# A change to a kernel

A Trainium2 kernel in raw Bass. Each change is traced through the code before it is run; then its result is given, and at the end why.

## The inputs

From the reference program:

~~~python
D_MODEL = 1024
BATCH = 1
SEQ = 512
DEPTH = 2
N_MIXERS = 2
N_POOL_GROUPS = 4
POOL_GROUP = D_MODEL // N_POOL_GROUPS
POOL_WINDOWS = (2, 4, 8, 16)
N_HEADS = 16
QK_NOPE = 64
QK_ROPE = 32
V_HEAD = 64
Q_LORA = D_MODEL // 4
KV_LORA = D_MODEL // 8
ROPE_THETA = 10000.0
D_FF = 11 * D_MODEL // 4
Q_BLOCK = 128
EPS = 1e-6
N_MOD = 9
N_POOL_LAYERS = (DEPTH + 1) // 2
N_MLA_LAYERS = DEPTH // 2
ATTN_SCALE = (QK_NOPE + QK_ROPE) ** -0.5
HEAD_DIM = 64
SB_HEADS = 8
SB_WIDTH = SB_HEADS * HEAD_DIM
NSA_HEADS = 8
NSA_KV_HEADS = 2
NSA_GROUP = NSA_HEADS // NSA_KV_HEADS
NSA_WIDTH = NSA_HEADS * HEAD_DIM
NSA_KV_WIDTH = NSA_KV_HEADS * HEAD_DIM
NSA_BRANCHES = 3
CMP_LEN = 32
CMP_STRIDE = 16
CMP_HIDDEN = 256
SEL_BLOCK = 64
SEL_TOP_N = 8
WINDOW = 512
NORM_EPS = 1e-6
FORCED_BONUS = 1e4
NEG_INF = -1e30
N_IN = 4 * SB_WIDTH + NSA_WIDTH + 6 * NSA_KV_WIDTH + NSA_BRANCHES * NSA_HEADS + NSA_WIDTH + 2 * D_MODEL
_drawn_inputs = setup_inputs
def setup_inputs(seed=0):
    out = dict(first_inputs(seed))
    for name, value in second_inputs(seed + 1).items():
        if name != "x":
            out[name + "_2"] = value
    return out
def setup_inputs(seed=0):
    import zlib
    import numpy as np
    out = dict(_drawn_inputs(seed))
    spreads = {}
    factors = {'pool_b': 3.956,
     'mla_q_norm': 6.183,
     'norm_g_2': 8.0,
     'q_norm_g_2': 8.0,
     'k_norm_g_2': 8.0,
     'cmp_pe_2': 8.0,
     'cmp_b1_2': 8.0}
    for name, (base, spread) in spreads.items():
        noise = np.random.default_rng([zlib.crc32(name.encode()), seed]).standard_normal(out[name].shape)
        drawn = base * np.exp(spread * noise) if base else spread * noise
        out[name] = __import__('jax').numpy.asarray(drawn.astype(out[name].dtype))
    for name, factor in factors.items():
        out[name] = (out[name] * factor).astype(out[name].dtype)
    return out
~~~

## The kernel

This version passes the check below. Parts that the changes do not touch are left out, as marked.

~~~python
from contextlib import ExitStack
import numpy as np
import concourse.bass as bass
from concourse import mybir
ALU = mybir.AluOpType
ACT = mybir.ActivationFunctionType
AXX = mybir.AxisListType.X
F32 = mybir.dt.float32
F32R = mybir.dt.float32r
I32 = mybir.dt.int32
P = 128
D = 1024
S = 512
NC = D // P
FF = 2816
NF = FF // P
UNIT = NC * P
RAW, RING, LEAD = 2, 4, 2
PAIRS = (NF - 2) // 2
# ... lines 20 to 41 left out
    def give(self, instruction, label):
        self.given += 1
        assert self.values[label] == self.given, (label, self.values[label], self.given)
        instruction.then_inc(self.sem, 1)
# ... lines 46 to 56 left out
        self.engine, self.sem, self.n = engine, sem, 0
# ... lines 58 to 81 left out
def kernel_program(nc, stream, ada, xT, params, consts, constsr, pool_band, mla_rope, rope_cst,
                   pos, w2, held, out, NU):
    col = param_columns()
    with ExitStack() as ctx:
# ... lines 86 to 107 left out
        par = at("par", [P, col.n])
        mod_base = top[0]
        mod = at("mod", [P, 18, NC])
        acol = at("acol", [P, NC])
        bcol = at("bcol", [P, NC])
        silu_c = at("silu_c", [P, NC])
# ... lines 114 to 139 left out
        ada_in_t = nc.alloc_sbuf_tensor_at("ada_in_t", [P, 8, D], F32, offset=region)
        ada_in_a = nc.alloc_sbuf_tensor_at("ada_in_a", [P, 4, D], F32, offset=a_base)
        ada_in_end = nc.alloc_sbuf_tensor_at("ada_in_end", [P, 2, D], F32, offset=a_base + 16 * 4 * S)
        ada_raw = at("ada_raw", [P, 2, D])
        silu_row = at("silu_row", [P, D])
        def first_block(c, which):
            n = 2 * c + which
            return (ada_in_t[:, n] if n < 8 else ada_in_a[:, n - 8] if n < 12 else
                    ada_in_end[:, n - 12] if n < 14 else ada_raw[:, n - 14])
# ... lines 149 to 175 left out
        z_hi = at("z_hi", [P, 4, D], F32R)
        z_lo = at("z_lo", [P, 4, D], F32R)
# ... lines 178 to 182 left out
        psum = ctx.enter_context(nc.psum_tensor("psum", [P, 8, S], F32))
# ... lines 184 to 188 left out
        c_loaded, small_loaded = sem("c_loaded"), sem("small_loaded")
# ... lines 190 to 192 left out
        shift_sums, columns_made, shift_by_dve = sem("shift_sums"), sem("columns_made"), sem("shift_by_dve")
        mod_biased = sem("mod_biased")
        row_spread, row_ready, mod_blocks = sem("row_spread"), sem("row_ready"), sem("mod_blocks")
# ... lines 196 to 219 left out
        value = Signal(sem("values"))
# ... lines 221 to 259 left out
        FFNS = ("ffn0", "ffn1", "ffn2", "ffn3")
# ... lines 261 to 289 left out
        def plan_ffn(L):
# ... lines 291 to 300 left out
            for q in range(2):
                value.plan((L, "silu", q))
# ... lines 303 to 315 left out
            for j in range(PAIRS):
# ... lines 317 to 324 left out
                value.plan((L, j, 1), (L, j, 2))
# ... lines 326 to 370 left out
        def split_hi(act, u):
# ... lines 372 to 377 left out
            act.activation(w_hi[:, u % RING], tile, ACT.Copy,
# ... lines 379 to 421 left out
        def dense_first(pe, L, u, g, units, lag=0):
# ... lines 423 to 454 left out
        def preload(act, function):
            if Preload.count:
                act.wait_ge(preloaded, Preload.count)
            act.activation(warm[:], eps[:, 0:1], function).then_inc(preloaded, 1)
            Preload.count += 1
        WIDE = 64
        def column_sums(pe, squares, b, place, first=False):
            for t in range(4):
                at_ = (4 * place + t) * WIDE
                mm = pe.matmul(psum[:, b, at_:at_ + WIDE], squares[:, t * P:(t + 1) * P], ones[:, 0:WIDE],
                               start=(first and t == 0), stop=True, skip_group_check=True)
            return mm
        def sum_columns(b, place):
            return psum[:, b, 4 * place * WIDE:4 * (place + 1) * WIDE:WIDE]
        def keep_busy(pe, b, count):
            for _ in range(count):
                pe.matmul(psum[:, b, 0:P], ident[:], ones[:], start=True, stop=True, skip_group_check=True)
        def spread_pe(pe, label, row, b):
            pe.wait_ge(inverses.sem, inverses.at(label))
            for t in range(4):
                mm = pe.matmul(psum[:, b, t * P:(t + 1) * P], stat[:, row, t:t + 1].broadcast_to((P, P)),
                               ident[:], start=(t == 0), stop=(t == 3), skip_group_check=True)
            spread.give(mm, label)
        def first_squares_act(act):
            for c in range(NC):
# ... lines 480 to 489 stand in the diff
            dve.wait_ge(sq_ready.sem, sq_ready.at(("ffn0", "pre", 0)))
            for c in range(1, NC):
                dve.wait_ge(sq_ready.sem, sq_ready.at(("ffn0", "pre", c)))
                op = dve.tensor_tensor(total, total, square_tiles[c], ALU.add)
                if c < NC - 1:
                    order.step(op)
                else:
                    x_squares.give(op, ("ffn0", "pre"))
        def full_root_act(act, L):
            act.wait_ge(sums.sem, sums.at((L, "pre", NC - 1)))
            roots.give(act.activation(stat[:, 3], sum_columns(4, 0), ACT.Sqrt, bias=eps[:, 0:1]), (L, "pre"))
        def full_pe(pe, L):
            pe.wait_ge(x_squares.sem, x_squares.at((L, "pre")))
            sums.give(column_sums(pe, square_tiles[0], 4, 0, first=True), (L, "pre", NC - 1))
        def gathered_pe(pe, L):
            for part, c in enumerate((NC - 2, NC - 1)):
                pe.wait_ge(x_squares.sem, x_squares.at((L, "pre", c)))
                sums.give(column_sums(pe, sq[:, part], 4, 0, first=(part == 0)), (L, "pre", c))
        def gather_dve(dve, order, L, c):
            def square(to):
                return dve.scalar_tensor_tensor(out=to, in0=X[:, c], scalar=1.0 / D, in1=X[:, c],
# ... lines 511 to 530 left out
        def pre_act(act, L, shift=None, between=None):
            for c in range(NC):
                act.wait_ge(scaled.sem, scaled.at((L, c)))
                if shift is None:
                    op = act.activation(h_hi[:, c], tb[:, c % 2], ACT.Copy)
                else:
                    op = act.activation(h_hi[:, c], tb[:, c % 2], ACT.Identity, bias=mod[:, shift, c:c + 1])
                part_hi.give(op, (L, c))
                if L in FFNS:
                    full.give(act.activation(h_full[:, c], tb[:, c % 2], ACT.Identity, bias=mod[:, shift, c:c + 1]),
# ... lines 541 to 550 left out
        def low_dve(dve, L, c, shift):
# ... lines 552 to 554 left out
            else:
                op = dve.scalar_tensor_tensor(out=h_lo[:, c], in0=tb[:, c % 2], scalar=mod[:, shift, c:c + 1],
                                              in1=h_hi[:, c].bitcast(F32), op0=ALU.add, op1=ALU.subtract)
            h_ready.give(op, (L, c))
        def column_dve(dve, own_order, to, gains, index, weight=1.0):
            dve.wait_ge(mod_biased, index - 1)
            own_order.step(dve.scalar_tensor_tensor(out=to[:], in0=mod[:, index], scalar=1.0, in1=gains,
# ... lines 562 to 564 left out
        def pre_dve(dve, L, columns, shift=None):
# ... lines 566 to 571 left out
        def post_chunk_act(act, L, n, g, y, scale=1.0 / 32, bias=0.0):
# ... lines 573 to 593 left out
        def post_chunk_dve(dve, own_order, L, n, g, y):
# ... lines 595 to 600 left out
            if L == "pool":
                b = col.at["pool_b"] + n
                op = dve.tensor_scalar(y(n), bank(g + n), par[:, b:b + 1], pool_col[:, 0, n:n + 1],
# ... lines 604 to 610 left out
            product = dve.scalar_tensor_tensor(out=rstd[:] if n == 0 else tb[:, 1], in0=X[:, n], scalar=2.0 / D,
# ... lines 612 to 685 left out
                own_order.link(dve.tensor_tensor(ta[:, c % 2], y(c), psum[:, 6], ALU.mult))
                moved[c] = own_order.n
            move(0)
            for c in range(NC):
                dve.wait_ge(own_order.sem, moved[c])
                x_ready.give(dve.tensor_tensor(X[:, c], X[:, c], ta[:, c % 2], ALU.add), (L, c))
                if c == 0:
                    dve.wait_ge(spread.sem, spread.at((F, "s")))
                else:
                    low_dve(dve, after, c - 1, shift)
                dve.wait_ge(x_ready.sem, x_ready.at((L, c)))
                scale_dve(dve, after, c, columns)
                if c + 1 < NC:
                    if c >= 1:
                        dve.wait_ge(x_ready.sem, x_ready.at((L, c - 1)))
                    move(c + 1)
            low_dve(dve, after, NC - 1, shift)
        def row_pe(pe):
            pe.wait_ge(value.sem, value.at("silu_c"))
            for k in range(NC):
# ... lines 706 to 715 stand in the diff
            g = col.at["norm_g"] + c
            act.wait_ge(mod_blocks, c + 1)
            act.activation(acol[:, c:c + 1], mod[:, 1, c:c + 1], ACT.Identity, scale=par[:, g:g + 1],
                           bias=par[:, g:g + 1]).then_inc(columns_made, 1)
            made = c + 1 + sum(e < c for e in SHIFT_BY_PE)
# ... lines 721 to 727 stand in the diff
                act.wait_ge(shift_by_dve, c - sum(e < c for e in SHIFT_BY_PE) + 1)
            act.wait_ge(columns_made, made)
        def first_chunk_act(act, c):
            act.wait_ge(scaled.sem, scaled.at(("ffn0", c)))
            part_hi.give(act.activation(h_hi[:, c], h_full[:, c], ACT.Identity, scale=acol[:, c:c + 1],
                                        bias=mod[:, 0, c:c + 1]), ("ffn0", c))
            full.give(act.activation(h_full[:, c], h_full[:, c], ACT.Identity, scale=acol[:, c:c + 1],
                                     bias=mod[:, 0, c:c + 1]), ("ffn0", c))
        def dot_dve(dve, row, j, n):
# ... lines 737 to 745 stand in the diff
        def first_scale_dve(dve, c):
            scaled.give(dve.tensor_tensor(h_full[:, c], X[:, c], psum[:, 5], ALU.mult), ("ffn0", c))
        def first_low_dve(dve, c):
            dve.wait_ge(part_hi.sem, part_hi.at(("ffn0", c)))
            dve.wait_ge(full.sem, full.at(("ffn0", c)))
            h_ready.give(dve.tensor_tensor(h_lo[:, c], h_full[:, c], h_hi[:, c].bitcast(F32), ALU.subtract), ("ffn0", c))
        def first_chunks_dve(dve, u0):
            dve.wait_ge(spread.sem, spread.at(("ffn0", "pre")))
            first_scale_dve(dve, 0)
            split_lo(dve, u0)
            split_lo(dve, u0 + 1)
# ... lines 757 to 763 stand in the diff
                first_low_dve(dve, c - 1)
                if c == 2:
                    split_lo(dve, u0 + 3)
            combine_u_dve(dve, "ffn0")
            first_low_dve(dve, NC - 1)
        def ada_block_dve(dve, t):
            j, n = divmod(t, NC)
            dve.wait_ge(ada_loaded[t % 2], 16 * ((t - 2 * NC) // 2 + 1))
            row, b = ada_raw[:, t % 2], col.at["ada_b"] + NC * j
            dve.scalar_tensor_tensor(out=row, in0=row, scalar=1.0, in1=silu_row[:], op0=ALU.mult, op1=ALU.mult,
                                     accum_out=mod[:, j, n:n + 1]).then_inc(mod_blocks, 1)
            if n == NC - 1:
                dve.wait_ge(mod_blocks, NC * j)
                dve.tensor_tensor(mod[:, j], mod[:, j], par[:, b:b + NC], ALU.add).then_inc(mod_biased, 1)
        def gains(layer, sub):
            g = col.at["norm_g"] + 48 * layer + 16 * sub
            return lambda k: par[:, g + 8 * k:g + 8 * k + 8]
        POST = {"ffn0": (gains(0, 0), 2, 0.5, "pool"), "pool": (gains(0, 1), 5, 1.0, "ffn1"),
                "ffn1": (gains(0, 2), 8, 0.5, "ffn2"), "ffn2": (gains(1, 0), 11, 0.5, "mla"),
                "mla": (gains(1, 1), 14, 1.0, "ffn3"), "ffn3": (gains(1, 2), 17, 0.5, ("hy", 0))}
        PRE = {"pool": (gains(0, 1), 3), "ffn1": (gains(0, 2), 6), "ffn2": (gains(1, 0), 9),
               "mla": (gains(1, 1), 12), "ffn3": (gains(1, 2), 15)}
        def ahead(L):
            after = POST[L][3]
            return None if after == "pool" else own[after, "u"] + LEAD
        def post_columns(dve, own_order, L):
            own_gains, gate, weight, after = POST[L]
            column_dve(dve, own_order, bcol, own_gains(1), gate, weight)
            if L not in FFNS:
                next_columns(dve, own_order, L)
        def next_columns(dve, own_order, L):
            after = POST[L][3]
            if after in PRE:
                next_gains, shift = PRE[after]
                column_dve(dve, own_order, acol, next_gains(0), shift + 1)
        def follow(dve, own_order, L, y):
            after = POST[L][3]
            if after in PRE:
                post_dve(dve, own_order, L, y, after, acol, PRE[after][1])
            else:
# ... lines 804 to 823 stand in the diff
            return [tile[:, 2 * k + odd, HALF * second:HALF * second + HALF] for k in range(4)]
        def moving_h(odd, second):
            return list(zip(halves_of(h_hi, odd, second), halves_of(h_lo, odd, second)))
        def moving_t(x):
            return [(t_hi[:, x, k], t_lo[:, x, k]) for k in range(4)]
        def kept(name):
            return {"p1": std[:], "p5": rstd[:], "u2": sq[:, 0], "u3": sq[:, 1]}[name]
        def two(tile):
            return tile.rearrange("p (a n) -> p a n", a=2)
        def pair_pe(pe, L, j):
            u = own[L, j]
            of_a, of_b, of_c = pair_banks(j)
            def product(r, b, moving, first):
                pe.wait_ge(lo_ready, u + r + 1)
                for half in range(2):
                    mm = three_passes(pe, psum[:, b, HALF * half:HALF * half + HALF],
                                      unit_blocks(u + r, range(4 * half, 4 * half + 4)), moving,
                                      first=(first and half == 0), skip=True)
                prod.give(mm, ("u", u + r))
            def bank_free(name):
# ... lines 844 to 856 left out
            product(2, of_b, moving_t(T2), False)
            bank_free("g1")
            product(3, of_a, moving_h(1, 0), True)
            pe.wait_ge(snap.sem, snap.at((L, j, "u2")))
            if j == 0:
                pe.wait_ge(combined_lo.sem, combined_lo.at((L, T3)))
            product(4, of_b, moving_t(T3), False)
            product(5, of_c, moving_h(1, 1), False)
            pe.wait_ge(snap.sem, snap.at((L, j, "u3")))
            if j == 0:
                pe.wait_ge(combined_lo.sem, combined_lo.at((L, T4)))
            product(6, of_b, moving_t(T4), False)
        def first_chunks_pe(pe, L, u0, g0):
            late = {2: (0, 1), 3: (2,), 4: (3,), 5: (4,), 6: (5,), 7: (6, 7)}
            def chunk(m, c):
                if c == 0:
                    pe.wait_ge(lo_ready, u0 + m + 1)
                    free_bank(pe, g0 + m)
                mm = three_passes(pe, bank(g0 + m), unit_blocks(u0 + m, [c]), chunks_of(h_hi, h_lo, [c]),
                                  first=(c == 0), last=(c == NC - 1), skip=True)
# ... lines 877 to 884 stand in the diff
                for m in range(2, 4):
                    for late_c in late.get(c, ()):
                        chunk(m, late_c)
                if c < 2:
                    keep_busy(pe, 7, 6)
        def ffn_pe(pe, L):
            u0, g0 = own[L, "u"], own[L, "g"]
            if L == "ffn0":
                row_pe(pe)
                pe.wait_ge(small_loaded, 32)
                keep_busy(pe, 7, 12)
# ... lines 896 to 902 stand in the diff
            else:
                dense_first(pe, L, u0, g0, 4)
            for j in range(PAIRS):
                pair_pe(pe, L, j)
            u1, g1 = own[L, "down"], own[L, "gd"]
            for k in range(24):
                n, m = divmod(k, 3)
                ks = range(8 * m, min(8 * m + 8, NF))
                pe.wait_ge(lo_ready, u1 + k + 1)
                if n == 0:
                    pe.wait_ge(a_ready.sem, a_ready.at((L, ks[-1] // 2)))
                if m == 0:
                    free_bank(pe, g1 + n)
                    if n == 1:
                        pe.wait_ge(joined.sem, joined.at((L, PAIRS - 1, "m1")))
                    if n >= 4:
                        pe.wait_ge(sq_ready.sem, sq_ready.at((L, "post")) + 2 * (n - 4) + 1)
                mm = three_passes(pe, bank(g1 + n), unit_blocks(u1 + k, range(len(ks))),
                                  [(a_block_hi(q), a_lo[:, q]) for q in ks], first=(m == 0), last=(m == 2))
                prod.give(mm, ("u", u1 + k))
            post_pe(pe, L)
        def keep_act(act, L, j, name, r, until):
# ... lines 925 to 928 left out
            snap.give(act.activation(kept(name), psum[:, b], ACT.Copy), (L, j, name))
        def gate_act(act, L, j, side):
            act.wait_ge(joined.sem, joined.at((L, j, ("g1", "g2")[side])))
            value.give(act.activation(ta[:, side], ta[:, side], ACT.Silu), (L, j, side + 1))
        A_HI_AFTER = (0, 0, 0, 0, 1, 1, 2, 2, 4, 4, 6)
        def a_hi_act(act, L, i):
            act.wait_ge(prod.sem, prod.at(("u", own[L, PAIRS - 1] + A_HI_AFTER[i])))
# ... lines 936 to 939 left out
            a_hi_ready.give(act.activation(a_two_hi(i), a_two(i), ACT.Copy, scale=-1.0 if i else 1.0), (L, i))
# ... lines 941 to 945 left out
        def pair_act(act, L, j):
            u, final = own[L, j], j == PAIRS - 1
# ... lines 948 to 958 left out
            if final:
                a_hi_act(act, L, 2)
                a_hi_act(act, L, 3)
            split_hi(act, u + 7)
            if final:
                a_hi_act(act, L, 4)
            keep_act(act, L, j, "u3", 4, "m2")
            split_hi(act, u + 8)
            gate_act(act, L, j, 0)
            if final:
                a_hi_act(act, L, 5)
            split_hi(act, u + 9)
            gate_act(act, L, j, 1)
            if final:
                a_hi_act(act, L, 6)
                a_hi_act(act, L, 7)
        def combine_hi_act(act, L, x):
            act.wait_ge(combined.sem, combined.at((L, x)))
            combined_hi.give(act.activation(t_hi[:, x], t_sum[:, x], ACT.Copy), (L, x))
# ... lines 978 to 989 stand in the diff
            combine_hi_act(act, L, U)
            for q in range(2):
                split_hi(act, u0 + 4 + q)
                combine_hi_act(act, L, (T2, T3)[q])
                act.wait_ge(prod.sem, prod.at(("g", g0 + 2 * q)))
                value.give(act.activation(ta[:, q], bank(g0 + 2 * q), ACT.Silu), (L, "silu", q))
            split_hi(act, u0 + 6)
            combine_hi_act(act, L, T4)
            for j in range(PAIRS):
                pair_act(act, L, j)
            u1, g1 = own[L, "down"], own[L, "gd"]
            preload(act, ACT.Sqrt)
            for k in range(24):
                if k:
                    split_hi(act, u1 + k + LEAD)
                if k < 3:
                    a_hi_act(act, L, 8 + k)
                if k % 3 == 2:
                    post_chunk_act(act, L, k // 3, g1, y_ffn)
# ... lines 1009 to 1011 left out
        def sum_1_dve(dve, L, j):
            if j < PAIRS:
# ... lines 1014 to 1016 left out
        def sum_2_dve(dve, L, j):
            if j < PAIRS:
# ... lines 1019 to 1031 left out
        def products_dve(dve, L, j):
            q = 2 + 2 * j
            dve.wait_ge(value.sem, value.at((L, j, 2)))
# ... lines 1035 to 1038 left out
        def pair_dve(dve, L, j):
            u, final = own[L, j], j == PAIRS - 1
# ... lines 1041 to 1092 left out
        def plain_dve(dve, L, q):
            g = own[L, "g"] + 2 * q
            dve.wait_ge(value.sem, value.at((L, "silu", q)))
            dve.wait_ge(prod.sem, prod.at(("g", g + 1)))
            evac.give(dve.tensor_tensor(a[:, q], ta[:, q], bank(g + 1), ALU.mult), ("g", g))
        def ffn_dve(dve, own_order, L, gains, mods):
# ... lines 1099 to 1110 left out
            if ADA[L]:
                ada_blocks_dve(dve, L, 0, FIRST_ROWS[L])
            for j in range(PAIRS):
                pair_dve(dve, L, j)
            u1, g1 = own[L, "down"], own[L, "gd"]
            products_dve(dve, L, PAIRS - 1)
# ... lines 1117 to 1119 left out
            for k in range(24):
# ... lines 1121 to 1125 left out
                if k == 23 and L == "ffn1":
                    sum_1_dve(dve, "ffn2", 0)
                if k == 21:
                    next_columns(dve, own_order, L)
                if k % 3 == 2:
                    post_chunk_dve(dve, own_order, L, k // 3, g1, y_ffn)
            follow(dve, own_order, L, y_ffn)
        def add_weights(pool, L, j):
            if j < PAIRS:
                pool.wait_ge(*own[L, j, "a21"])
                pool.wait_ge(summed.sem, summed.at((L, j, 1)))
                pool.dma_start(xr[:, 0], stream[home[L, j, "a11"][2]], accum_op=ALU.add).then_inc(added, 16)
        def ada_piece(pool, t):
            if t == 2 * NC:
                pool.wait_ge(shift_by_dve, NC - len(SHIFT_BY_PE))
            else:
                pool.wait_ge(mod_blocks, t - 1 - NC)
            pool.dma_start(ada_raw[:, t % 2], ada[t]).then_inc(ada_loaded[t % 2], 16)
        def ffn_pool(pool, L):
            add_weights(pool, L, 0)
            t = ADA[L][0] * NC + (0 if L == "ffn0" else 2) if ADA[L] else 18 * NC
            if ADA[L]:
                for _ in range(FIRST_ROWS[L] + (2 if L == "ffn0" else 0)):
# ... lines 1149 to 1155 stand in the diff
                add_weights(pool, L, j + 1)
            if ADA[L]:
                for t in range(t, min((ADA[L][-1] + 1) * NC + 2, 18 * NC)):
                    ada_piece(pool, t)
        def ffn_sp(sp, L):
            u = own[L, "u"]
            if L != "ffn0":
                fetch(sp, u)
                fetch(sp, u + 1)
            if L == "ffn3":
                fetch(sp, u + 2)
                fetch(sp, u + 3)
                sp.wait_ge(prod.sem, prod.at(("u", u - 1)))
            for name in ("a21", "a22", "last"):
                fetch(sp, (L, 0, name))
            if L not in ("ffn0", "ffn3"):
                fetch(sp, u + 2)
                fetch(sp, u + 3)
            for j in range(PAIRS):
                fetch(sp, (L, j, "a11"))
# ... lines 1176 to 1223 left out
        def pool_act(act, L, before):
# ... lines 1225 to 1228 left out
            for n in range(8):
                if n == 4:
                    act.wait_ge(stage_loaded, 16)
                    part_hi.give(act.activation(band_hi[:], band[:], ACT.Copy), (L, "band"))
# ... lines 1233 to 1241 left out
        def pool_dve(dve, own_order, L):
# ... lines 1243 to 1251 left out
            own_order.link(dve.tensor_tensor(pool_col[:, 0], bcol[:], par[:, scale:scale + NC], ALU.mult))
            own_order.step(dve.tensor_scalar(pool_col[:, 1], par[:, scale:scale + NC], 1.0 / 32, None, ALU.mult))
            scaled.give(dve.tensor_tensor(pool_col[:, 2], pool_col[:, 1], par[:, b:b + NC], ALU.mult), (L, "columns"))
# ... lines 1255 to 1264 left out
            sum_1_dve(dve, "ffn1", 0)
# ... lines 1266 to 1327 left out
        def softmax_act(act, L, A, extra):
            last = 4 * A["tasks"]
            def hi(k):
# ... lines 1331 to 1336 left out
                turned_hi.give(act.activation(
                    A["place"](0, t, rows, n, i),
                    psum[0:rows, 6 + k % 2, 0:n * P].rearrange("p (a n) -> p a n", n=P), ACT.Copy), (L, k))
# ... lines 1340 to 1404 left out
        def evac_split_act(act, g, hi, factor=1.0):
            act.wait_ge(prod.sem, prod.at(("g", g)))
            evac_hi.give(act.activation(hi, bank(g), ACT.Copy, scale=factor), g)
# ... lines 1408 to 1548 left out
        def mla_extra(L):
# ... lines 1550 to 1569 left out
            def high(act, kind, p):
# ... lines 1571 to 1573 left out
                if kind == "v":
# ... lines 1575 to 1577 left out
                    evac_hi.give(act.activation(vt_hi[:, p % 2, :, 0:3:2, :], values_view(g), ACT.Copy), g)
                elif kind == "pv":
                    evac_split_act(act, g, on_hi[:, p])
                else:
                    act.wait_ge(prod.sem, prod.at(("g", g)))
                    for side, (rows, slot, hi, _) in enumerate(heads(kind, p)):
                        op = act.activation(hi[rows, slot], bank(g)[rows], ACT.Copy,
# ... lines 1585 to 1696 left out
        def split_value_act(act, label, src, hi, factor=1.0):
            act.wait_ge(scaled.sem, scaled.at(label))
            part_hi.give(act.activation(hi, src, ACT.Copy, scale=factor), label)
# ... lines 1700 to 1702 left out
        def mla_act(act, order, L):
            u, g = own[L, "u"], own[L, "g"]
            def zeros(c):
                tile = (qt_hi, qt_lo, kt_hi, kt_lo)[c // 2]
                rows, first = ((slice(96, 128), 0), (slice(0, 32), 1))[c % 2]
                act.activation(tile[rows, first:4:2], ones[rows, 0:1].unsqueeze(2).broadcast_to((32, 2, S)), ACT.Copy, scale=0.0)
            pre_act(act, L, 12, between=zeros)
            for tile in (vt_hi, vt_lo):
                op = act.activation(tile[:, :, :, 1, :].rearrange("p a b n -> p (a b) n"),
                                    ones[:, 0:1].unsqueeze(2).broadcast_to((P, 8, 64)), ACT.Copy, scale=0.0)
# ... lines 1713 to 1727 left out
            for rows, first in ((slice(64, 96), 0), (slice(32, 64), 1)):
                op = act.activation(kt_hi[rows, first:4:2], tb[rows, 1:2].broadcast_to((32, 2, S)), ACT.Copy)
# ... lines 1730 to 1741 left out
        def out_act(act, L, u, g, y):
            preload(act, ACT.Sqrt)
# ... lines 1744 to 1752 left out
        def mla_dve(dve, order, L):
# ... lines 1754 to 1764 left out
            for c in range(2):
                scaled.give(dve.scalar_tensor_tensor(out=ta[:, c], in0=lat[:, c], scalar=par[:, qn + c:qn + c + 1],
                                                     in1=psum[:, 6], op0=ALU.mult, op1=ALU.mult), (L, "cq", c))
            dve.wait_ge(spread.sem, spread.at((L, "nkv")))
            scaled.give(dve.scalar_tensor_tensor(out=tb[:, 0], in0=lat[:, 2], scalar=par[:, kn:kn + 1],
# ... lines 1770 to 1942 left out
        def plan_hybrid(l):
# ... lines 1944 to 1961 left out
            for c in range(4):
                plan_unit(cur.g)
                evac.plan(("g", group()))
                value.plan((L, "za", c))
# ... lines 1966 to 2033 left out
            value.plan((L, "trig", 0), (L, "trig", 1), (L, "zb", 0), (L, "zb", 3), (L, "hid", 0), (L, "gates"),
# ... lines 2035 to 2220 left out
        def sb_out_act(act, L, p):
            act.wait_ge(evac.sem, evac.at(("g", own[L, "sbg", p])))
            part_hi.give(act.activation(ya_hi[:, p], rstd[:], ACT.Copy), (L, "ya", p))
        def sb_dve(dve, order, L):
# ... lines 2225 to 2250 left out
            def out(p, phase):
                g = own[L, "sbg", p]
                if phase == 0:
# ... lines 2254 to 2256 left out
                    dve.wait_ge(value.sem, value.at((L, "za", p)))
# ... lines 2258 to 2342 left out
        def merge_act(act, L, k):
            for f in merge_ends(k - 1):
# ... lines 2345 to 2348 left out
                if kind == "ga":
                    if i >= 2:
                        act.wait_ge(filled.sem, filled.at((L, MERGE.index(("a", i - 2, unit - i % 2 - 1)))))
# ... lines 2352 to 2370 left out
        def merge_dve(dve, L, k):
            for f in merge_ends(k - 1):
                kind, i, unit = MERGE[f]
                if kind == "a":
                    dve.wait_ge(prod.sem, prod.at(("f", L, f)))
                    dve.wait_ge(gated.sem, gated.at((L, MERGE.index(("ga", i, unit - 2 + i % 2)))))
# ... lines 2377 to 2385 left out
        def nsa_extra(L):
            def copy_low_act(act, x):
# ... lines 2388 to 2391 left out
                evac_hi.give(act.activation(low_part[HALVES[x % 2], 0], sparse_out(x)[HALVES[1 - x % 2]], ACT.Copy), g)
# ... lines 2393 to 2398 left out
            def gate_dve(dve, c):
                dve.wait_ge(evac.sem, evac.at(("g", own[L, "ng", 2 * c + 1])))
                dve.wait_ge(value.sem, value.at((L, "zb", c)))
                scaled.give(dve.tensor_tensor(rstd[:], rstd[:], zb[:, c], ALU.mult), (L, "yz", c))
            def gated_high_act(act, c):
                act.wait_ge(scaled.sem, scaled.at((L, "yz", c)))
                part_hi.give(act.activation(nq_hi[:, c], rstd[:], ACT.Copy), (L, "yb", c))
# ... lines 2406 to 2446 left out
        def item_gain(l, n):
# ... lines 2448 to 2450 left out
            return par[:, c:c + 1]
        def item_act(act, l, n):
# ... lines 2453 to 2457 left out
            sq_ready.give(act.activation(item(n)[0], bank(g), ACT.Copy, scale=item_gain(l, n)), (L, "n", n))
# ... lines 2459 to 2479 left out
        def inverses_act(act, L):
            act.wait_ge(rstd_ready.sem, rstd_ready.at((L, "n")))
            part_hi.give(act.activation(inv_hi[0:2 * ITEMS], rstd[0:2 * ITEMS], ACT.Copy), (L, "inv"))
# ... lines 2483 to 2503 left out
        def item_hi_act(act, L, n):
            act.wait_ge(scaled.sem, scaled.at((L, "rot", n)))
            for rows, side in SIDES:
                if n < 4:
                    op = act.activation((nq_first, nq_second)[side][rows, n], item_scaled(n)[rows], ACT.Copy)
                    continue
                for half in (rows, OTHER[side]):
                    op = act.activation(keys_hi[half, side, n - 4], item_scaled(n)[rows], ACT.Copy)
# ... lines 2512 to 2560 left out
        def key_hi_act(act, L):
            act.wait_ge(scaled.sem, scaled.at((L, "rot", 6)))
            for rows, side in SIDES:
                op = act.activation(kc_hi[rows, side], tb[rows, 1, KEY["turned"]], ACT.Copy)
# ... lines 2565 to 2573 left out
        def hybrid_pe(pe, l):
# ... lines 2575 to 2615 left out
            def compressed(kv):
                to = g + G_W[kv]
                pe.wait_ge(value.sem, value.at((L, "hid", kv)))
# ... lines 2619 to 2697 left out
        def hybrid_act(act, order, l, before):
# ... lines 2699 to 2712 left out
            for c in range(8):
                split_hi(act, u + c + RING)
                if l == 0 and c == 1:
                    act.wait_ge(stage_loaded, own[L, "loaded0"])
                    part_hi.give(act.activation(crr[:], cload[:], ACT.Copy), "crr")
# ... lines 2718 to 2723 left out
                for rows, side in SIDES:
                    op = act.activation(sb_keys(c - 4)[0][rows, side], bank(g + c)[rows], ACT.Copy)
                evac_hi.give(op, g + c)
            for c in range(4):
                split_hi(act, u + 8 + c + RING)
                act.wait_ge(evac.sem, evac.at(("g", g + 8 + c)))
                value.give(act.activation(za[:, c], za[:, c], ACT.Silu), (L, "za", c))
# ... lines 2731 to 2733 left out
            for t in range(4):
                act.wait_ge(prod.sem, prod.at(("g", g + 12 + t)))
                evac_hi.give(act.activation(
                    va_hi[:, t, :, 0:3:2, :], bank(g + 12 + t).rearrange("p (a b n) -> p a b n", a=4, b=2),
                    ACT.Copy), g + 12 + t)
# ... lines 2739 to 2745 left out
            def trig(k):
                act.wait_ge(scaled.sem, scaled.at((L, "angle", k)))
                value.give(act.activation((rsin, rcos)[k][:], flat((tb, sq)[k], TAB), ACT.Sin), (L, "trig", k))
            def gate_hidden(n):
                act.wait_ge(evac.sem, evac.at(("g", g + G_Z[n])))
                value.give(act.activation(zb[:, ZB[n]], zb[:, ZB[n]], ACT.Silu), (L, "zb", ZB[n]))
            def hidden_silu(kv):
                b1 = col.at["cmp_b1"] + 4 * l + 2 * kv
                act.wait_ge(evac.sem, evac.at(("g", g + G_T[kv])))
                act.activation(hid[:, 0], hid[:, 0], ACT.Silu, bias=par[:, b1:b1 + 1])
                value.give(act.activation(hid[:, 1], hid[:, 1], ACT.Silu, bias=par[:, b1 + 1:b1 + 2]),
# ... lines 2757 to 2759 left out
            part_hi.give(act.activation(pick[0:2 * ITEMS].rearrange("p (a b) -> p a b", b=64),
                                        ident[0:2 * ITEMS, 0:2 * ITEMS].unsqueeze(2).broadcast_to((2 * ITEMS, 2 * ITEMS, 64)),
                                        ACT.Copy), (L, "pick"))
# ... lines 2763 to 2765 left out
            act.wait_ge(value.sem, value.at((L, "trig", 1)))
# ... lines 2767 to 2799 left out
            for t in range(4):
                act.wait_ge(prod.sem, prod.at(("g", g + G_N + t)))
                evac_hi.give(act.activation(
                    nv[:, t, :, 0:4:3, :],
                    bank(g + G_N + t)[:, 0:256].rearrange("p (a b n) -> p a b n", a=2, b=2), ACT.Copy), g + G_N + t)
# ... lines 2805 to 2809 left out
            value.give(act.activation(gt[:], gt[:], ACT.Sigmoid), (L, "gates"))
# ... lines 2811 to 2820 left out
            evac_hi.give(act.activation(vc[0:NCMP, 0:4:3, :],
                                        bank(g + G_W[1])[0:NCMP, 0:P].rearrange("p (a n) -> p a n", a=2),
                                        ACT.Copy), g + G_W[1])
# ... lines 2824 to 2831 left out
            preload(act, ACT.Sqrt)
            for n in range(NC):
                split_hi(act, u + n + LEAD)
        def tables_dve(dve, order, L):
# ... lines 2836 to 2859 left out
            dve.wait_ge(value.sem, value.at((L, "trig", 1)))
            order.step(dve.tensor_scalar(rsin[:], rsin[:], rc[:, 1:2], None, ALU.mult))
        def hybrid_dve(dve, order, l):
# ... lines 2863 to 2865 left out
            if l == 1:
                full_dve(dve, L)
                pre_dve(dve, L, par[:, ng:ng + 8])
# ... lines 2869 to 2909 left out
            order.link(dve.tensor_scalar(qgain[:], par[:, c:c + 1], 0.125, None, ALU.mult))
# ... lines 2911 to 2921 left out
            for kv in range(2):
                pe_col = col.at["cmp_pe"] + 32 * l + 16 * kv
                dve.wait_ge(evac.sem, evac.at(("g", g + kv)))
                for side in range(2):
                    for a in range(2):
                        blocks_of = zk[:, kv, side].rearrange("p (j b) -> p b j", b=8)[:, :, a:a + 31]
                        dst = f_sum[kv][:].rearrange("p (q s j) -> p q s j", q=16, s=2)[:, 8 * a:8 * a + 8, side]
                        op = dve.tensor_tensor(dst, blocks_of,
                                               par[:, pe_col + 8 * a:pe_col + 8 * a + 8].unsqueeze(2).broadcast_to((P, 8, 31)),
# ... lines 2931 to 2978 left out
            dve.wait_ge(value.sem, value.at((L, "gates")))
# ... lines 2980 to 3025 left out
        value.plan("silu_c")
        plan_ffn("ffn0")
        plan_pool("pool")
        plan_ffn("ffn1")
        plan_ffn("ffn2")
# ... lines 3031 to 3041 left out
        def _(sp):
# ... lines 3043 to 3046 left out
            sp.dma_start(par[:, NC:], params[:, NC:]).then_inc(small_loaded, 16)
            for c in range(NC):
                for which in (1, 0):
                    sp.dma_start(first_block(c, which), ada[NC * which + c]).then_inc(first_loaded[c][which], 16)
# ... lines 3051 to 3054 left out
            for u in range(own["pool", "u"], own["ffn1", "u"]):
                fetch(sp, u)
            ffn_sp(sp, "ffn1")
            ffn_sp(sp, "ffn2")
# ... lines 3059 to 3070 left out
        def _(pool):
            ffn_pool(pool, "ffn0")
            add_squares_gpsimd(pool, "pool")
            ffn_pool(pool, "ffn1")
            ffn_pool(pool, "ffn2")
# ... lines 3076 to 3078 left out
                by_dve = own[("hy", l), "u"] + RING
                if l:
                    lows_gpsimd(pool, first, by_dve)
                merge_units = own[("hy", l), "uf"] + LEAD
                lows_gpsimd(pool, by_dve + DVE_LOWS, merge_units)
                first = merge_units + MERGE_UNITS
            lows_gpsimd(pool, first, own["units"])
        @block.tensor
        def _(pe):
            pe.wait_ge(c_loaded, 32)
            ffn_pe(pe, "ffn0")
            pool_pe(pe, "pool")
            ffn_pe(pe, "ffn1")
            ffn_pe(pe, "ffn2")
            mla_pe(pe, "mla")
            ffn_pe(pe, "ffn3")
            hybrid_pe(pe, 0)
            hybrid_pe(pe, 1)
        @block.scalar
        def _(act):
# ... lines 3099 to 3106 stand in the diff
            split_hi(act, 1)
            ffn_act(act, "ffn0", 0)
            pool_act(act, "pool", "ffn0")
            ffn_act(act, "ffn1", 6)
            ffn_act(act, "ffn2", 9)
            mla_act(act, order, "mla")
            ffn_act(act, "ffn3", 15)
            hybrid_act(act, order, 0, "ffn3")
            hybrid_act(act, order, 1, ("hy", 0))
        @block.vector
        def _(dve):
            order = Chain(dve, dve_own)
            for g in range(4):
                evac.give(dve.memset(eps[:, 2 * g:2 * g + 2], EPS), ("g", g))
# ... lines 3121 to 3128 stand in the diff
            ffn_dve(dve, order, "ffn2", gains(1, 0), 9)
            mla_dve(dve, order, "mla")
            ffn_dve(dve, order, "ffn3", gains(1, 2), 15)
            hybrid_dve(dve, order, 0)
            hybrid_dve(dve, order, 1)
def mla_units(units, blocks, w_in, w_uq, w_uk, w_uv, w_o):
    f = np.float32
    rotary = np.tile(w_in[:, 384:416], (1, 4))
    latents = blocks(np.concatenate([w_in[:, :384], rotary], 1))
    nope = w_uq[:, :, :64].reshape(256, 1024)
    turning = [4 * r + h for r in range(4) for h in (3, 1, 0, 2)]
    rope = w_uq[:, turning, 64:].reshape(256, 512)
    queries = units(blocks(nope))
    keys = units(w_uk.reshape(P, 8, P).transpose(1, 0, 2))
    values = w_uv.reshape(1, P, UNIT)
    return [units(latents), units(blocks(rope)), queries[:1], keys, values, queries[1:],
            units(blocks(w_o))]
def hybrid_units(units, blocks, w_in, cmp_w1, w_up_a, w_up_b, w_out):
    f = np.float32
    names = ("sb_q", "sb_k", "sb_v", "sb_z", "n_q", "n_kc", "n_vc", "n_ks", "n_vs", "n_kw", "n_vw",
             "n_gate", "n_z", "gate_a", "gate_b")
    widths = (512, 512, 512, 512, 512, 128, 128, 128, 128, 128, 128, 24, 512, D, D)
# ... lines 3151 to 3217 left out
def kernel(x, c, ada_w, ada_b, norm_g, ffn_w_in, ffn_w_out, pool_w, pool_b, pool_scale, mla_w_in,
# ... lines 3219 to 3238 left out
        first = units(np.stack([gate, up], 1)[:2])
        pairs = [units(np.concatenate([m[q, half::2], m[q + 1, half::2]]))
                 for q in range(2, NF, 2) for m in (gate, up) for half in range(2)]
        down = blocks(w_out)
        second = np.concatenate([units(down[n]) for n in range(NC)])
        return [first, *pairs, second]
    def pool_units():
        w = a_(pool_w)[0]
        return [w.reshape(2, 4, P, 2 * P).transpose(0, 2, 1, 3).reshape(2, P, UNIT)]
    stages = ffn_units(0, 0) + pool_units() + ffn_units(0, 1) + ffn_units(1, 0)
    stages += mla_units(units, blocks, *(a_(v)[0] for v in (mla_w_in, mla_w_uq, mla_w_uk, mla_w_uv, mla_w_o)))
    stages += ffn_units(1, 1)
    for layer in range(2):
        stages += hybrid_units(units, blocks, *(a_(v)[layer] for v in (w_in_2, cmp_w1_2, w_up_a_2, w_up_b_2, w_out_2)))
    stream = np.concatenate(stages)
    def columns(v):
        return a_(v).reshape(-1, P).T
    doubled = lambda v: np.concatenate([v, v], -1)
    params = np.concatenate([
        columns(c), columns(ada_b), columns(norm_g), columns(pool_b), columns(pool_scale),
# ... lines 3259 to 3265 stand in the diff
    inputs = {"stream": stream, "ada": ada, "xT": xT, "params": params}
    inputs.update(tables)
    inputs["pos"] = np.broadcast_to(a_(positions_2), (P, S))
    w2 = a_(cmp_w2_2).reshape(2, 2, 2, P, 64)
    gap = np.zeros((2, 2, P, 64), f)
    inputs["w2"] = np.concatenate([gap, w2[:, 0], gap, w2[:, 1]], -1).transpose(0, 2, 1, 3)
    nc = bacc.Bacc("TRN2", target_bir_lowering=False, num_devices=1)
    arrays, aps = {}, {}
    for name, v in inputs.items():
        arrays[name + "_in"] = np.ascontiguousarray(v)
        aps[name] = nc.dram_tensor(name + "_in", v.shape, mybir.dt.from_np(v.dtype),
                                   kind="ExternalInput").ap()
    out = nc.dram_tensor("out_x", (P, NC, S), F32, kind="ExternalOutput").ap()
    held = nc.dram_tensor("x_held", (P, NC, S), F32, kind="Internal").ap()
    kernel_program(nc, held=held, out=out, NU=len(stream), **aps)
    r = run_bass_kernel_spmd(nc, [arrays], core_ids=[0])
    return r.results[0]["out_x"].transpose(2, 1, 0).reshape(1, S, D)
~~~

## The check

Each version is built for the chip and then run in the instruction-level simulator with its race detector on. The run must end, and the outputs must be finite and agree with the reference within bounds. A version can fail by a data race, a semaphore race, a deadlock, NaN or inf, wrong values, a read of memory that it has not written, or a refusal by the build. The simulator fills memory that was never written with NaN and refuses most reads of bytes that still belong to an earlier tile. The race detector takes semaphore waits and drains, with what follows from them, as order. Queue order serves between TensorE's matmuls and transposes, except in the row-tile case below; on another engine it does not order a compute instruction's write after an earlier compute instruction's read, whatever the distance. It also counts as data races, when nothing orders them, two engines on one PSUM bank and 32-partition quadrant, reads included; two matmuls from different row tiles of one tiling mode into one bank and quadrant; and two Pool instructions in which different Q7 cores both read or both write the same 16 partitions, the cores being counted from each operand's start partition. A wait on an engine's compute instruction covers its earlier compute instructions. Most reads of SBUF or PSUM bytes last written under another tensor's name are refused, padding included.

## Change 1, to the kernel above

~~~diff
--- before.py
+++ after.py
@@ -480,10 +480,12 @@
                 if c % 2 == 0:
                     act.wait_ge(x_loaded[c // 2], 16)
                 sq_ready.give(act.activation(square_tiles[c], X[:, c], ACT.Square, scale=1.0 / 32), ("ffn0", "pre", c))
-                if c == 3:
-                    act.wait_ge(row_spread, 1)
-                    act.activation(silu_row[:, 0:S], psum[:, 0], ACT.Copy)
-                    act.activation(silu_row[:, S:D], psum[:, 1], ACT.Copy).then_inc(row_ready, 1)
+                if c == 1:
+                    act.wait_ge(c_loaded, 32)
+                    value.give(act.activation(silu_c[:], par[:, 0:NC], ACT.Silu), "silu_c")
+            act.wait_ge(row_spread, 1)
+            act.activation(silu_row[:, 0:S], psum[:, 0], ACT.Copy)
+            act.activation(silu_row[:, S:D], psum[:, 1], ACT.Copy).then_inc(row_ready, 1)
             full_root_act(act, "ffn0")
         def first_squares_dve(dve, order):
             total = square_tiles[0]
@@ -706,10 +708,12 @@
                 mm = pe.matmul(psum[:, k // 4, k % 4 * P:k % 4 * P + P], silu_c[:, k:k + 1].broadcast_to((P, P)),
                                ident[:], start=(k % 4 == 0), stop=(k % 4 == 3), skip_group_check=True)
             mm.then_inc(row_spread, 1)
+        def shift_bank(c):
+            return (6, 4)[SHIFT_BY_PE.index(c) % 2]
         def shift_pe(pe, c):
             pe.wait_ge(first_loaded[c][0], 16)
             for k in range(NC):
-                mm = pe.matmul(psum[:, 6, c:c + 1], first_block(c, 0)[:, k * P:k * P + P], silu_c[:, k:k + 1],
+                mm = pe.matmul(psum[:, shift_bank(c), c:c + 1], first_block(c, 0)[:, k * P:k * P + P], silu_c[:, k:k + 1],
                                start=(k == 0), stop=(k == NC - 1), skip_group_check=True)
             mm.then_inc(shift_sums, 1)
         def columns_act(act, c):
@@ -721,7 +725,7 @@
             if c in SHIFT_BY_PE:
                 b = col.at["ada_b"] + c
                 act.wait_ge(shift_sums, SHIFT_BY_PE.index(c) + 1)
-                act.activation(mod[:, 0, c:c + 1], psum[:, 6, c:c + 1], ACT.Identity,
+                act.activation(mod[:, 0, c:c + 1], psum[:, shift_bank(c), c:c + 1], ACT.Identity,
                                bias=par[:, b:b + 1]).then_inc(columns_made, 1)
                 made += 1
             else:
@@ -737,9 +741,10 @@
             b = col.at["ada_b"] + NC * j + n
             return dve.tensor_tensor_reduce(out=row, in0=row, in1=silu_row[:], op0=ALU.mult, op1=ALU.add, scale=1.0,
                                             scalar=par[:, b:b + 1], accum_out=mod[:, j, n:n + 1])
-        def first_dots_dve(dve, c):
+        def first_scale_dot_dve(dve, c):
             dve.wait_ge(first_loaded[c][1], 16)
             dot_dve(dve, first_block(c, 1), 1, c).then_inc(mod_blocks, 1)
+        def first_shift_dot_dve(dve, c):
             if c not in SHIFT_BY_PE:
                 dve.wait_ge(first_loaded[c][0], 16)
                 dot_dve(dve, first_block(c, 0), 0, c).then_inc(shift_by_dve, 1)
@@ -757,7 +762,8 @@
             first_low_dve(dve, 0)
             for c in range(1, NC):
                 first_scale_dve(dve, c)
-                first_dots_dve(dve, c)
+                first_scale_dot_dve(dve, c)
+                first_shift_dot_dve(dve, c)
                 if c == 1:
                     split_lo(dve, u0 + 2)
                     continue
@@ -804,20 +810,21 @@
                 g = col.at["norm_g_2"]
                 post_dve(dve, own_order, L, y, after, par[:, g:g + 8], None)
         ADA = {"ffn0": range(2, 8), "ffn1": range(8, 13), "ffn2": range(13, 18), "ffn3": ()}
-        SHIFT_BY_PE = (0, 1, 3, 5)
-        FIRST_ROWS = {"ffn0": 2, "ffn1": 0, "ffn2": 0}
-        DOWN_ROWS = {"ffn0": (0, 1, 1, 1, 1, 1, 1, 2, 1, 1, 2, 2, 1, 2, 1, 2, 2, 1, 2, 1, 2, 0, 0, 0),
+        SHIFT_BY_PE = (1, 2, 4, 6)
+        FIRST_PAIR = {"ffn0": 1, "ffn1": 0, "ffn2": 0}
+        FIRST_ROWS = {"ffn0": 0, "ffn1": 0, "ffn2": 0}
+        DOWN_ROWS = {"ffn0": (0, 1, 1, 2, 2, 1, 2, 2, 1, 2, 2, 1, 2, 2, 1, 2, 2, 1, 2, 2, 1, 0, 0, 0),
                      "ffn1": (0, 1, 1, 1, 1, 1, 1, 1, 1, 1, 2, 1, 1, 1, 1, 1, 1, 2, 1, 1, 1, 0, 0, 0)}
         DOWN_ROWS["ffn2"] = DOWN_ROWS["ffn1"]
         def ada_blocks_dve(dve, L, first, count):
             for t in range(NC * ADA[L][0] + first, NC * ADA[L][0] + first + count):
                 ada_block_dve(dve, t)
         def ada_pair_dve(dve, L, j, m):
-            if ADA[L] and j < PAIRS - 1:
-                ada_blocks_dve(dve, L, FIRST_ROWS[L] + 2 * j + m, 1)
+            if ADA[L] and FIRST_PAIR[L] <= j < PAIRS - 1:
+                ada_blocks_dve(dve, L, FIRST_ROWS[L] + 2 * (j - FIRST_PAIR[L]) + m, 1)
         def ada_down_dve(dve, L, k):
             if ADA[L]:
-                ada_blocks_dve(dve, L, FIRST_ROWS[L] + 2 * (PAIRS - 1) + sum(DOWN_ROWS[L][:k]), DOWN_ROWS[L][k])
+                ada_blocks_dve(dve, L, FIRST_ROWS[L] + 2 * (PAIRS - 1 - FIRST_PAIR[L]) + sum(DOWN_ROWS[L][:k]), DOWN_ROWS[L][k])
         def pair_banks(j):
             return (0, 2, 1) if j % 2 else (7, 4, 5)
         def halves_of(tile, odd, second):
@@ -877,8 +884,8 @@
                 if c == NC - 1:
                     prod.give(mm, ("u", u0 + m))
             for c in range(NC):
-                if c in SHIFT_BY_PE[1:]:
-                    shift_pe(pe, c)
+                if c in (0, 1, 3, 5):
+                    shift_pe(pe, c + 1)
                 pe.wait_ge(h_ready.sem, h_ready.at((L, c)))
                 for m in range(2):
                     chunk(m, c)
@@ -896,7 +903,6 @@
                 full_pe(pe, L)
                 keep_busy(pe, 7, 4)
                 spread_pe(pe, (L, "pre"), 5, 5)
-                shift_pe(pe, 0)
                 keep_busy(pe, 7, 8)
                 pe.wait_ge(row_ready, 1)
                 first_chunks_pe(pe, L, u0, g0)
@@ -978,12 +984,13 @@
         def ffn_act(act, L, shift):
             u0, g0 = own[L, "u"], own[L, "g"]
             if L == "ffn0":
-                preload(act, ACT.Silu)
                 for c in range(NC):
                     columns_act(act, c)
                     first_chunk_act(act, c)
                     if c < 2:
                         split_hi(act, u0 + 2 + c)
+                    if c == 2:
+                        preload(act, ACT.Silu)
             else:
                 pre_act(act, L, shift)
                 preload(act, ACT.Silu)
@@ -1149,7 +1156,7 @@
                     ada_piece(pool, t)
                     t += 1
             for j in range(PAIRS):
-                if ADA[L] and j < PAIRS - 1:
+                if ADA[L] and FIRST_PAIR[L] <= j < PAIRS - 1:
                     ada_piece(pool, t)
                     ada_piece(pool, t + 1)
                     t += 2
@@ -3099,8 +3106,6 @@
             order = Chain(act, act_own)
             act.dma_start(par[:, 0:NC], params[:, 0:NC]).then_inc(c_loaded, 16)
             act.dma_start(ident[:], consts[:, IDENT * P:(IDENT + 1) * P]).then_inc(c_loaded, 16)
-            act.wait_ge(c_loaded, 32)
-            value.give(act.activation(silu_c[:], par[:, 0:8], ACT.Silu), "silu_c")
             act.wait_ge(evac.sem, 4)
             first_squares_act(act)
             split_hi(act, 0)
@@ -3121,8 +3126,9 @@
             first_squares_dve(dve, order)
             dve.wait_ge(small_loaded, 32)
             dve.wait_ge(row_ready, 1)
-            first_dots_dve(dve, 0)
+            first_scale_dot_dve(dve, 0)
             full_dve(dve, "ffn0")
+            first_shift_dot_dve(dve, 0)
             ffn_dve(dve, order, "ffn0", gains(0, 0), 0)
             pool_dve(dve, order, "pool")
             ffn_dve(dve, order, "ffn1", gains(0, 2), 6)
@@ -3259,7 +3265,7 @@
         columns(mla_q_norm), columns(mla_kv_norm), columns(norm_g_2), columns(doubled(a_(q_norm_g_2))),
         columns(doubled(a_(k_norm_g_2))), columns(cmp_b1_2), columns(cmp_pe_2)], 1)
     ada = np.array(a_(ada_w).transpose(0, 2, 1)).reshape(144, P, D)
-    for n in (0, 1, 3, 5):
+    for n in (1, 2, 4, 6):
         ada[n] = a_(ada_w)[0, :, n * P:(n + 1) * P].reshape(NC, P, P).transpose(1, 0, 2).reshape(P, D)
     xT = a_(x)[0].T.reshape(NC, P, S).transpose(1, 0, 2)
     tables = constants()
~~~

### Trace

1. The diff, hunk by hunk.
- `first_squares_act`: the `silu_c` activation moves in at c == 1 behind `c_loaded` 32; the `silu_row` copies from banks 0 and 1 move after the loop.
- `shift_bank`, `shift_pe`, `columns_act`: shift sums alternate between banks 6 and 4.
- `first_dots_dve` splits into a scale dot (`mod_blocks`) and a shift dot (`shift_by_dve`); `first_chunks_dve` calls both.
- `SHIFT_BY_PE = (1, 2, 4, 6)`, new `FIRST_PAIR`, `FIRST_ROWS` 0, new `DOWN_ROWS["ffn0"]`, ada indices shifted.
- `first_chunks_pe`: at c = 0, 1, 3, 5 it issues `shift_pe(pe, c + 1)`; `shift_pe(pe, 0)` leaves `ffn_pe`.
- `ffn_act`: the Silu preload moves to c == 2 (`warm`, `preloaded`).
- `ffn_pool`: pair pieces start at `FIRST_PAIR`.
- Scalar block: the old `silu_c` activation and its `c_loaded` wait are removed.
- Vector block: shift dot 0 follows `full_dve`.
- Host: `ada` rows 1, 2, 4, 6 get the matmul layout.

2. Can the moved `silu_c` deadlock? ScalarE gives it after square 1, needing only its own two DMAs (`c_loaded` 32). `row_pe` waits on `value.at("silu_c")` and increments `row_spread`; ScalarE waits on that after square 7. `silu_c` is still the first `value.give`, matching `value.plan("silu_c")`. The removed `c_loaded` wait returns at c == 1, and squares 0 and 1 read only `X`. TensorE reaches `full_pe` after `row_pe`, so `full_root_act` can complete. `first_scale_dot_dve(0)` needs `row_ready`, given before the root. No cycle forms here.

3. Banks and counts for the shifts: `shift_bank` gives c = 1 → 6, 2 → 4, 4 → 6, 6 → 4. `made` in `columns_act`: c = 0 gives 1, c = 1 gives 3, c = 2 gives 5, c = 3 gives 6, c = 7 gives 8 + 4 = 12, equal to the increments issued. `shift_by_dve` comes from c = 0, 3, 5, 7, and the waits are 1, 3 − 2 + 1 = 2, 5 − 3 + 1 = 3, 7 − 4 + 1 = 4. `shift_sums` waits are 1 to 4, in TensorE's order 1, 2, 4, 6. The host list matches `SHIFT_BY_PE`, and row 0 now keeps the dot layout that `dot_dve` takes.

4. Is bank 6 shared without order? `shift_pe(1)` writes column 1 at PE c = 0, and ScalarE reads it after `shift_sums` 1. `shift_pe(4)` writes at PE c = 3, after the PE waited on `h_ready` (ffn0, 2). That comes from `first_low_dve(2)`, which waits on `full.at(("ffn0", 2))`, a ScalarE instruction later than the read in `columns_act(1)`. The check lets that wait cover the earlier read, so the pair is ordered.

5. Bank 4 is new for the shifts. An earlier user is `full_root_act`, reading `sum_columns(4, 0)`. `shift_pe(2)` is issued at PE c = 1, after `h_ready` (ffn0, 0), which follows ScalarE's `first_chunk_act(0)`, itself after the root. `shift_pe(6)` at PE c = 5 follows `h_ready` (ffn0, 4), hence `columns_act(2)`'s read. While ScalarE reads column 2 or 6, TensorE writes `bank(g0 + m)` and bank 7. `evac.give(..., ("g", g))` for g in 0..3 and the `row_ready` wait point to banks 0 to 3 for those groups; the body of `bank` is left out. The later writer is pair 0, `pair_banks(0) = (7, 4, 5)`, issued after `h_ready` (ffn0, 7), which covers `columns_act(6)`. The Trainium skill's page "PSUM — Partial Sum Buffer" states that a first matmul clears the written-bits of its bank and not the data; each shift group opens with `start=(k == 0)` and nothing else accumulates in bank 4 or 6 meanwhile.

6. Does the chunk chain still advance? VectorE: scale 0, low 0, then for c: scale c, dots c, and for c ≥ 2 low c − 1. Trip c = 0: ScalarE needs `mod_blocks` 1 and `shift_by_dve` 1, both issued before `ffn_dve`. Trip c = 1: `shift_pe(1)` precedes the PE's wait on `h_ready` 0. Trip c = 2: `shift_pe(2)` needs the PE past c = 0, which needs low 0 and `lo_ready` u0 + 2, both issued early. Trip c = 4: `shift_pe(4)` needs `h_ready` 2, given on VectorE's trip c = 3, and the late chunks at PE c = 2 need `lo_ready` u0 + 4, from `split_lo(u0 + 3)` on trip c = 2. Trip c = 6: `shift_pe(6)` needs `h_ready` 4, given on trip 5, which needs only `first_chunk_act(4)`. Every wait has an earlier producer.

7. Ada block counts. ffn0 owns t = 16..63, 48 blocks, with PAIRS = 10. Pairs j = 1..8 take 16 blocks. `DOWN_ROWS["ffn0"]`: 0+1+1 = 2, then six times (2, 2, 1) = 30, then zeros: 24 entries, sum 32. Total 48, indices contiguous, last block 16 + 16 + 31 = 63.

8. Pool against VectorE. Pool first loads t = 16, 17 (0 + 2 pieces). At j = 0 it only runs `add_weights(1)`. At j = 1 it issues t = 18, waiting `mod_blocks` 18 − 1 − 8 = 9 (block 16), and t = 19, waiting 10 (block 17), then `add_weights(2)`. At j = 8 it issues 32, 33 behind blocks 30, 31, which VectorE runs in pair 8. The tail runs 34..65. In ffn1 the same pattern holds at j = 0: pieces 66, 67 wait on blocks 64, 65 of pair 0, then `add_weights(1)`. So `add_weights(j + 1)` follows both blocks of pair j; a hang needs VectorE to depend on those weights before block m = 1 of pair j. The body of `pair_dve` is left out. Slot reuse is closed by the `mod_blocks` wait on t − 2.

9. The first pieces overwrite `ada_raw`, which holds `first_block(7, 0)` and `first_block(7, 1)` (n = 14, 15). t = 16 waits `shift_by_dve` 8 − 4 = 4, the shift dot of c = 7, since 7 stays on VectorE. t = 17 waits `mod_blocks` 8, the scale dot of c = 7. Both overwrites are ordered.

10. Are the mod rows ready for their readers? `bcol` needs row 2 (`mod_biased` 1), finished in pair 4. `next_columns` at k == 21 needs row 4 (`mod_biased` 3), blocks 32..39; all 48 blocks are issued by k = 20. The bias add waits `mod_blocks` ≥ 8j: after block (j, 7) the count is 8 + 8(j − 2) + 8 = 8j. These agree.

11. The preloads. The Silu preload still waits on `preloaded` through `Preload.count` before rewriting `warm`, and reads `eps` after the `evac` 4 wait. The Trainium skill's page "ScalarE: Activation LUTs" states that the compiler places a table load before each activation that needs one, so the new order costs time only. `silu_row` is read by dots only after `dve.wait_ge(row_ready, 1)`, and banks 0 and 1 are rewritten only after `pe.wait_ge(row_ready, 1)`.

12. No fault was found in the printed lines. The riskiest new access is the `shift_pe(2)` write into bank 4 after the root's read, closed by `pe.wait_ge(h_ready.sem, h_ready.at((L, c)))` at c = 0. The remaining doubt lies in the omitted `pair_dve`, `full_dve` and `bank`. The version is expected to pass.

Verdict before the run: it passes the check (chance of passing: 85 in 100).

### Result

The version passed the check. It also gave the right result on a Trainium2 chip.

## Why change 1 passed

A near version failed with a data race:

~~~text
PsumBankConflict: PSUM bank conflict (core 0): PE WRITE(psum) and the earlier Activation READ(psum) both use PSUM bank 6, partitions 0-31, and nothing orders them: the earlier instruction is Activation instruction #22 and engine PE is only synchronized with Activation instructions through #19.
Prior Instruction I-20537 : ACT Activation wait:S[shift_sums]>=1 out=[dt.float32@mod_61_set+1:[[144, 128], [1, 1]]] in=[dt.float32@psum_set+3073:[[4096, 128], [1, 1]], dt.float32@par_60_set+9:[[363, 128], [1, 1]], 1, 0] func=ActivationFunctionType.Identity  update:S[columns_made]++1
[cut]
~~~

From that version to this one:

~~~diff
--- before.py
+++ after.py
@@ -709,8 +709,10 @@
                                ident[:], start=(k % 4 == 0), stop=(k % 4 == 3), skip_group_check=True)
             mm.then_inc(row_spread, 1)
+        def shift_bank(c):
+            return (6, 4)[SHIFT_BY_PE.index(c) % 2]
         def shift_pe(pe, c):
             pe.wait_ge(first_loaded[c][0], 16)
             for k in range(NC):
-                mm = pe.matmul(psum[:, 6, c:c + 1], first_block(c, 0)[:, k * P:k * P + P], silu_c[:, k:k + 1],
+                mm = pe.matmul(psum[:, shift_bank(c), c:c + 1], first_block(c, 0)[:, k * P:k * P + P], silu_c[:, k:k + 1],
                                start=(k == 0), stop=(k == NC - 1), skip_group_check=True)
             mm.then_inc(shift_sums, 1)
@@ -724,5 +726,5 @@
                 b = col.at["ada_b"] + c
                 act.wait_ge(shift_sums, SHIFT_BY_PE.index(c) + 1)
-                act.activation(mod[:, 0, c:c + 1], psum[:, 6, c:c + 1], ACT.Identity,
+                act.activation(mod[:, 0, c:c + 1], psum[:, shift_bank(c), c:c + 1], ACT.Identity,
                                bias=par[:, b:b + 1]).then_inc(columns_made, 1)
                 made += 1
~~~

The weak place is the pair of shift sums for c = 1 and c = 2. The change issues `shift_pe(pe, c + 1)` one trip early, so of the `h_ready` waits `shift_pe(2)` follows only the one on `h_ready` (ffn0, 0). That wait covers ScalarE through `first_chunk_act(0)`, not the PSUM read in `columns_act(1)`.

In the near version every shift used `psum[:, 6, c:c + 1]`. I-20537 reads `psum_set+3073` = 6 × 512 + 1, bank 6 column 1, into `mod_61_set+1`: the read in `columns_act(1)`. The message is cut before it names the PE write; of the two shift groups that the differing lines move off bank 6, `shift_pe(6)` follows `h_ready` 4, which covers this read, so the write is `shift_pe(2)` into column 2. The rule comes from the message and from the Trainium skill's page "PSUM — Partial Sum Buffer": two engines on one bank and quadrant collide even at different addresses.

`return (6, 4)[SHIFT_BY_PE.index(c) % 2]` sends c = 2 to bank 4. Each bank is then reused two shifts later: `shift_pe(4)` after `h_ready` 2, `shift_pe(6)` after `h_ready` 4, both past the earlier read. The original kernel was safe on bank 6 alone because `shift_pe(1)` followed `h_ready` 0, which covered the read in `columns_act(0)`. The near version on a chip: not run.

The trace in hindsight. Steps 4 and 5 decided it: each reuse of banks 6 and 4 was tied to an `h_ready` wait. All counts recompute.

Step 2, "needing only its own two DMAs", is false: the activation also stands behind `act.wait_ge(evac.sem, 4)` and `x_loaded[0]` at 16. Step 6, "needs only `first_chunk_act(4)`", is false: trip 5 first waits on `first_loaded[5][1]` and `first_loaded[5][0]`. Neither closes a cycle. Step 11, "still waits on `preloaded` through `Preload.count` before rewriting `warm`", does not hold for this preload: it is the first one in the printed ScalarE code, so there is no earlier preload to wait on and no earlier write of `warm`.

Step 5 guessed banks 0 to 3 for the left-out `bank`; step 8 rested on the left-out `pair_dve`. The pass settles both doubts, and the one on `full_dve`.

To carry over. When a matmul into PSUM is issued a trip earlier, find the waits TensorE has passed at the new place and check that they cover every other engine's earlier access to that bank and quadrant, also at other columns.
